# A change to a kernel

A Trainium2 kernel in Tile for eight cores. Each change is traced through the code before it is run; then its result is given, and at the end why.

## The inputs

From the reference program:

~~~python
D_MODEL = 2048
BATCH = 1
SEQ = 1024
DEPTH = 1
CHUNK = 64
EPS = 1e-6
D_A = D_MODEL // 2
A_HEADS = 8
A_DK = D_A // A_HEADS
A_DV = D_A // A_HEADS
D_B = D_MODEL // 2
CONV_W = 3
N_BRANCH = 2
IN_SIZES = (D_A, D_A, D_A, D_A, D_B, D_B, D_B, D_B)
IN_COLS = sum(IN_SIZES)
kernel_name = "hgrn2_shortconv_gated_hybrid"
_drawn_inputs = setup_float32
def setup_float32(seed: int = 0) -> dict:
    key = jax.random.key(0)
    ks = jax.random.split(key, 16)
    f32 = jnp.float32
    nrm = lambda k, shape, scale: (jax.random.normal(k, shape, f32) * scale)
    return {
        "x": nrm(ks[0], (BATCH, SEQ, D_MODEL), 1.0),
        "c": nrm(ks[1], (BATCH, D_MODEL), 1.0),
        "w_ada": nrm(ks[2], (DEPTH, D_MODEL, 3 * D_MODEL), D_MODEL ** -0.5),
        "b_ada": nrm(ks[3], (DEPTH, 3 * D_MODEL), 0.02),
        "g_pre": 1.0 + nrm(ks[4], (DEPTH, D_MODEL), 0.02),
        "w_in": nrm(ks[5], (DEPTH, D_MODEL, IN_COLS), D_MODEL ** -0.5),
        "lb_logits": nrm(ks[6], (DEPTH + 1, D_A), 0.1),
        "g_head_a": 1.0 + nrm(ks[7], (DEPTH, A_DV), 0.02),
        "conv_w": nrm(ks[8], (DEPTH, CONV_W, D_B), CONV_W ** -0.5),
        "conv_b": nrm(ks[9], (DEPTH, D_B), 0.02),
        "w_up_a": nrm(ks[10], (DEPTH, D_A, D_MODEL), D_A ** -0.5),
        "w_up_b": nrm(ks[11], (DEPTH, D_B, D_MODEL), D_B ** -0.5),
        "w_merge": nrm(ks[12], (DEPTH, D_MODEL, N_BRANCH * D_MODEL), D_MODEL ** -0.5),
        "b_merge": nrm(ks[13], (DEPTH, N_BRANCH * D_MODEL), 0.02),
        "w_o": nrm(ks[14], (DEPTH, D_MODEL, D_MODEL), D_MODEL ** -0.5),
        "g_post": 1.0 + nrm(ks[15], (DEPTH, D_MODEL), 0.02),
    }
def setup_float32(seed=0):
    import zlib
    import numpy as np
    out = dict(_drawn_inputs(seed))
    spreads = {}
    factors = {'g_pre': 3.018,
     'lb_logits': 3.998,
     'g_head_a': 64.0,
     'conv_b': 37.842,
     'b_merge': 8.0,
     'g_post': 14.766}
    for name, (base, spread) in spreads.items():
        noise = np.random.default_rng([zlib.crc32(name.encode()), seed]).standard_normal(out[name].shape)
        drawn = base * np.exp(spread * noise) if base else spread * noise
        out[name] = __import__('jax').numpy.asarray(drawn.astype(out[name].dtype))
    for name, factor in factors.items():
        out[name] = (out[name] * factor).astype(out[name].dtype)
    return out
def setup_inputs():
    return {k: jnp.asarray(v).astype(jnp.bfloat16) for k, v in setup_float32(0).items()}
~~~

## The kernel

This version passes the check below.

~~~python
from concourse import mybir
import concourse.bass as bass
from concourse.libnrt import ArmIdentity, get_fabric
from concourse.masks import make_identity
BF = mybir.dt.bfloat16
F32 = mybir.dt.float32
U16 = mybir.dt.uint16
A = mybir.AluOpType
AF = mybir.ActivationFunctionType
G = [list(range(8))]
EPS = 1e-6
D = 2048
KT = 16
def input_shard_spec():
    ax = ("core_a", "core_b", "hbm")
    return {
        "w_up_a": (None, None, ax),
        "w_up_b": (None, None, ax),
        "g_head_a": (None, None),
    }
def kernel(tc, ins, outs):
    nc = tc.nc
    out = outs[0]
    x = ins["x"][0]
    w_ada = ins["w_ada"][0]
    w_in = ins["w_in"][0]
    w_merge = ins["w_merge"][0]
    w_o = ins["w_o"][0]
    pid = nc.sync.partition_id()
    with tc.sbuf_pool(name="sb", bufs=1) as sb, tc.sbuf_pool(name="wk", bufs=1) as wk, \
            tc.psum_pool(name="ps", bufs=1) as pp:
        def slot(i, shape, name, dt=BF):
            return sb.tile(shape, dt, name=name, tag=f"t{i}")
        def big(name, shape=None, dt=F32):
            return pp.tile(shape or [128, 512], dt, name=name, tag="big", bufs=4)
        def tr(name, shape, dt):
            return pp.tile(shape, dt, name=name, tag="tr", bufs=2)
        def sc(name, shape, dt=F32):
            return pp.tile(shape, dt, name=name, tag="sc", bufs=1)
        def ob(name, shape, dt=F32):
            return pp.tile(shape, dt, name=name, tag="ob", bufs=1)
        nosync = mybir.DependencyInfo(mybir.DependencyClass.NoSync, mybir.DependencyReason.DATA)
        sync = mybir.DependencyInfo(mybir.DependencyClass.Sync, mybir.DependencyReason.DATA)
        last = {}
        def keep(key, one):
            if key in last:
                tc.add_manual_dep(one.ins, last[key].ins.name, nosync, reason="issue order")
            last[key] = one
            return one
        def ld(out, in_):
            return keep("ld", nc.sync.dma_start(out=out, in_=in_))
        def ln_exp_tables():
            tc.add_manual_dep(nc.scalar.preload_act_table_set("natural_log_exp_and_others").ins, last["act"].ins.name, nosync,
                              reason="table order")
        def act(*a, **k):
            return keep("act", nc.scalar.activation(*a, **k))
        last["act"] = nc.scalar.preload_act_table_set("natural_log_exp_and_others")
        vec = sb.tile([16, 128], BF, name="vec")
        vecb = sb.tile([16, 128], BF, name="vecb")
        vecc = sb.tile([4, 128], BF, name="vecc")
        xr = [slot(12, [128, D], "xr0"), slot(13, [128, D], "xr1"), slot(14, [128, D], "xr2"), slot(18, [128, D], "xr3")]
        nc.scalar.dma_start(out=vec[:, :], in_=ins["c"][0].rearrange("(r p) -> r p", p=128))
        for i in range(2):
            ld(xr[i][:], x[128 * i:128 * i + 128, :])
        ld(vecb[:, :], ins["g_pre"][0].rearrange("(r p) -> r p", p=128))
        ld(xr[2][0:32, :], x[256:512, :][bass.ds(pid * 32, 32), :])
        ada = [slot(j, [128, 4, 512], f"ada{j}") for j in range(4)]
        ada_v = w_ada.rearrange("(k p) e -> p k e", p=128)
        ld(ada[0][:], ada_v[:, 0:4, bass.ds(pid * 512, 512)])
        ld(vecc[:, :], ins["b_ada"][0][bass.ds(pid * 512, 512)].rearrange("(r p) -> r p", p=128))
        for j in range(1, 4):
            ld(ada[j][:], ada_v[:, 4 * j:4 * j + 4, bass.ds(pid * 512, 512)])
        for q in range(2):
            ld(xr[3][32 * q:32 * q + 32, :], x[256 * (q + 2):256 * (q + 3), :][bass.ds(pid * 32, 32), :])
        wm = [slot(8 + j, [128, 4, 2, 256], f"wm{j}") for j in range(4)]
        wm_v = w_merge.rearrange("(k p) (b e) -> p k b e", p=128, b=2)
        def after(load, event):
            tc.add_manual_dep(load.ins, event.ins.name, sync, reason="the exchange takes the DMA engines first")
            return load
        def load_wm(j, b):
            return ld(wm[j][:, :, b, :], wm_v[:, 4 * j:4 * j + 4, b, bass.ds(pid * 256, 256)])
        for j in range(2):
            load_wm(j, 0)
        vec2 = sb.tile([11, 128], BF, name="vec2")
        ld(vec2[0:2, :], ins["lb_logits"][:, bass.ds(pid * 128, 128)])
        ld(vec2[2:3, :], ins["g_head_a"][:, :])
        ld(vec2[3:6, :], ins["conv_w"][0][:, bass.ds(pid * 128, 128)])
        ld(vec2[6:7, :], ins["conv_b"][:, bass.ds(pid * 128, 128)])
        bm_src = ins["b_merge"][0].rearrange("(b c) -> b c", b=2)
        for b in range(2):
            ld(vec2[7 + 2 * b:9 + 2 * b, :], bm_src[b][bass.ds(pid * 256, 256)].rearrange("(r p) -> r p", p=128))
        ident = sb.tile([128, 128], BF, name="ident")
        make_identity(nc, ident[:])
        ones = sb.tile([128, 128], BF, name="ones")
        nc.gpsimd.memset(ones[:], 1.0)
        onef = wk.tile([128, 128], F32, name="onef", tag="b")
        nc.gpsimd.memset(onef[:], 1.0)
        eps = sb.tile([128, 1], F32, name="eps")
        nc.vector.memset(eps[:], EPS)
        def dv(one):
            return keep("dve", one)
        vps = sc("vps", [128, 16], BF)
        nc.tensor.transpose(vps[:], vec[:], ident[0:16, 0:16])
        Vc = sb.tile([128, 16], F32, name="Vc")
        dv(nc.vector.tensor_copy(Vc[:], vps[:]))
        ce = sb.tile([128, 16], F32, name="ce")
        act(ce[:], Vc[:], AF.Exp, scale=-1.0)
        cd = sb.tile([128, 16], F32, name="cd")
        dv(nc.vector.tensor_scalar(cd[:], ce[:], 1.0, None, A.add))
        cr = sb.tile([128, 16], F32, name="cr")
        dv(nc.vector.reciprocal(cr[:], cd[:]))
        cs = sb.tile([128, 16, 2], BF, name="cs")
        dv(nc.vector.tensor_tensor(cs[:, :, 0], cr[:], Vc[:], A.mult))
        c2 = sb.tile([128, 16], F32, name="c2")
        dv(nc.vector.tensor_tensor(c2[:], cr[:], Vc[:], A.mult))
        dv(nc.vector.tensor_tensor(cs[:, :, 1], c2[:], cs[:, :, 0], A.subtract))
        xT = [big(f"xT{j}", [128, 4, 256], BF) for j in range(4)]
        for i in range(2):
            for k in range(KT):
                nc.tensor.transpose(xT[k // 4][:, k % 4, 128 * i:128 * i + 128], xr[i][:, 128 * k:128 * k + 128], ident[:])
        dg = wk.tile([128, 4, 128], F32, name="dg", tag="lf")
        rps = sc("rps", [128, 352])
        Rt = wk.tile([128, 352], F32, name="Rt", tag="th")
        xR = sb.tile([128, KT, 256], F32, name="xR", tag="ys1")
        ss = [sb.tile([128, 1], F32, name=f"xss{i}") for i in range(4)]
        COL = [0, 128, 256, 288]
        ROWS = [128, 128, 32, 64]
        def sq(i):
            rows = ROWS[i]
            junk = slot(15 + i if i < 3 else 19, [128, D], f"junk{i}")
            if i != 1:
                act(junk[0:rows, :], xr[i][0:rows, :], AF.Square, accum_out=ss[i][0:rows, :])
            else:
                dv(nc.vector.scalar_tensor_tensor(junk[0:rows, :], xr[i][0:rows, :], 1.0, xr[i][0:rows, :],
                                                  A.mult, A.mult, accum_out=ss[i][0:rows, :]))
        def rstd(i):
            rows = ROWS[i]
            ln = sb.tile([128, 1], F32, name=f"xln{i}")
            act(ln[0:rows, :], ss[i][0:rows, :], AF.Ln, scale=1.0 / D, bias=eps[0:rows, :])
            rs = sb.tile([128, 1], F32, name=f"xrs{i}")
            act(rs[0:rows, :], ln[0:rows, :], AF.Exp, scale=-0.5)
            dv(nc.vector.tensor_scalar(dg[0:rows, i, 0:rows], ident[0:rows, 0:rows], rs[0:rows, 0:1], None, A.mult))
            return nc.tensor.matmul(rps[:, COL[i]:COL[i] + rows], onef[0:rows, :], dg[0:rows, i, 0:rows], start=True, stop=True,
                                    skip_group_check=True)
        xTo = [tr("xToA", [128, KT, 32], BF), tr("xToB", [128, KT, 64], BF)]
        xRo = [sb.tile([128, KT, 32], F32, name="xRoA", tag="ys0"), slot(15, [128, KT, 64], "xRoB", F32)]
        def own_t(i):
            rows = ROWS[2 + i]
            for k in range(KT):
                nc.tensor.transpose(xTo[i][:, k, :], xr[2 + i][0:rows, 128 * k:128 * k + 128], ident[0:rows, 0:rows])
        def own_r(i):
            lo, rows = COL[2 + i], ROWS[2 + i]
            dv(nc.vector.tensor_copy(Rt[:, lo:lo + rows], rps[:, lo:lo + rows]))
            dv(nc.vector.tensor_tensor(xRo[i][:], xTo[i][:], Rt[:, lo:lo + rows].unsqueeze(1).to_broadcast([128, KT, rows]),
                                       A.mult))
        sq(0)
        sq(1)
        rstd(0)
        rstd(1)
        dv(nc.vector.tensor_copy(Rt[:, 0:256], rps[:, 0:256]))
        own_t(0)
        sq(2)
        def xr_part(j):
            dv(nc.vector.tensor_tensor(xR[:, 4 * j:4 * j + 4, :], xT[j][:],
                                       Rt[:, 0:256].unsqueeze(1).to_broadcast([128, 4, 256]), A.mult))
        vpb = ob("vpb", [128, 16], BF)
        nc.tensor.transpose(vpb[:], vecb[:], ident[0:16, 0:16])
        V = sb.tile([128, 16], F32, name="V")
        dv(nc.vector.tensor_copy(V[:], vpb[:]))
        xr_part(0)
        xr_part(1)
        rstd(2)
        own_r(0)
        xr_part(2)
        xr_part(3)
        mps = ob("mps", [128, 4, 2])
        for k in range(KT):
            for c in range(4):
                nc.tensor.matmul(mps[:, c, :], ada[k // 4][:, k % 4, 128 * c:128 * c + 128], cs[:, k, :],
                                 start=(k == 0 and c == 0), stop=False, skip_group_check=True)
            if k == 0:
                for c in range(4):
                    nc.tensor.matmul(mps[:, c, 0:1], vecc[:], ident[0:4, c:c + 1], start=False, stop=False,
                                     skip_group_check=True)
        msb = sb.tile([128, 4, 2], F32, name="msb")
        keep("act", nc.scalar.copy(msb[:], mps[:]))
        mymod = sb.tile([128, 4], F32, name="mymod")
        mod_made = nc.gpsimd.tensor_tensor(mymod[:], msb[:, :, 0], msb[:, :, 1], A.add)
        mod = sb.tile([128, 8, 4], F32, name="mod")
        with tc.collective(replica_groups=G, shared_outs=[mod[:]], sems=2) as mc:
            recv, sent = mc.sems
            inc = mc.remote_dma_broadcast_einops(mod[:], mymod[:], remote_sem=recv, repeat="R p f -> S p R f", local_sem=sent)
            mc.wait_inc(recv, inc, acquire=[mod[:]])
        after(load_wm(2, 0), mod_made)
        load_wm(3, 0)
        for j in range(4):
            load_wm(j, 1)
        sq(3)
        warm = tr("warm", [128, 512], F32)
        for _ in range(12):
            nc.tensor.matmul(warm[:], ident[:], ada[3][:, 3, :], start=True, stop=True)
        modf = mod[:].rearrange("p r f -> p (r f)")
        gs = sb.tile([128, 16], F32, name="gs")
        dv(nc.vector.scalar_tensor_tensor(gs[:], modf[:, 16:32], 1.0, V[:], A.add, A.mult))
        hT = [sb.tile([128, 8, KT, 32], BF, name=f"hT{q}", tag=f"H{q}") for q in range(4)]
        h0v = hT[0][:].rearrange("p a b c -> p (a b c)").rearrange("p (k t) -> p k t", t=256)
        for k in range(KT):
            if k % 8 not in (1, 4, 6):
                dv(nc.vector.tensor_scalar(h0v[:, k, :], xR[:, k, :], gs[:, k:k + 1], modf[:, k:k + 1], A.mult, A.add))
            else:
                act(h0v[:, k, :], xR[:, k, :], AF.Identity, scale=gs[:, k:k + 1], bias=modf[:, k:k + 1])
        hown = sb.tile([128, 3, KT, 32], BF, name="hown", tag="xres")
        ht = sb.tile([128, KT, 32], F32, name="ht", tag="kz")
        nc.gpsimd.tensor_tensor(ht[:], xRo[0][:], gs[:].unsqueeze(2).to_broadcast([128, KT, 32]), A.mult)
        h_made = nc.gpsimd.tensor_tensor(hown[:, 0], ht[:], modf[:, 0:16].unsqueeze(2).to_broadcast([128, KT, 32]), A.add)
        mc.wait_inc(sent, nc.gpsimd.remote_dma_broadcast_local_sem_inc, acquire_for_writing=[mymod[:]], block_collective=True)
        def later():
            own_t(1)
            rstd(3)
            own_r(1)
            for k in range(KT):
                act(hown[:, 1:3, k, :], xRo[1][:, k, :].rearrange("p (q t) -> p q t", q=2), AF.Identity,
                    scale=gs[:, k:k + 1], bias=modf[:, k:k + 1])
        def send_h(qs):
            with tc.collective(replica_groups=G, shared_outs=[hT[q][:] for q in qs], sems=1) as cc:
                (recv,) = cc.sems
                inc = 0
                for q in qs:
                    inc += cc.remote_dma_broadcast_einops(hT[q][:], hown[:, q - 1], remote_sem=recv,
                                                          repeat="R p k t -> S p R k t")
                cc.wait_inc(recv, inc, acquire=[hT[q][:] for q in qs])
        send_h((1,))
        def hk(q, k):
            return h0v[:, k, :] if q == 0 else hT[q][:, :, k, :]
        pm = sb.tile([128, 128], F32, name="pm")
        nc.gpsimd.memset(pm[:], 0.0)
        for s in (-96, -64, -32, 0, 32, 64, 96):
            nc.gpsimd.affine_select(out=pm[:], in_=pm[:], compare_op=A.not_equal, fill=1.0, base=s,
                                    pattern=[[-1, 128]], channel_multiplier=1)
        cmask = sb.tile([128, 4, 128], BF, name="cmask")
        nc.gpsimd.memset(cmask[:], 1.0)
        nc.gpsimd.affine_select(out=cmask[:], in_=cmask[:], compare_op=A.is_ge, fill=0.0, base=0,
                                pattern=[[0, 4], [1, 128]], channel_multiplier=-1)
        nc.gpsimd.memset(cmask[0:64, :, 64:128], 0.0)
        smask = sb.tile([128, 512], BF, name="smask")
        nc.gpsimd.memset(smask[:], 1.0)
        nc.gpsimd.memset(smask[:].rearrange("p (c t) -> p c t", t=64)[:, :, 0:1], 0.0)
        at = sb.tile([128, 4, 128], BF, name="at")
        kz = sb.tile([128, 4, 2, 128], BF, name="kz", tag="kz")
        nc.gpsimd.memset(at[:], 0.0)
        nc.gpsimd.memset(kz[:], 0.0)
        u = sb.tile([128, 2 + 1024], BF, name="u")
        nc.gpsimd.memset(u[:, 0:2], 0.0)
        SEG = [1, 2, 5, 6, 0, 3, 4, 7]
        w_in_v = w_in.rearrange("(k p) e -> p k e", p=128)
        win = {}
        def load_win(n):
            s = SEG[n]
            win[s] = slot((n + 4) % 8, [128, KT, 128], f"win{s}")
            return ld(win[s][:], w_in_v[:, :, bass.ds(pid * 128 + s * 1024, 128)])
        after(load_win(0), h_made)
        for n in range(1, 8):
            load_win(n)
        wg = [slot(18 + j, [128, 8, 256], f"wg{j}") for j in range(2)]
        for j in range(2):
            ld(wg[j][:], ada_v[:, 8 * j:8 * j + 8, bass.ds(pid * 256 + 4096, 256)])
        wu = [slot(12, [128, 8, 256], "wua"), slot(13, [128, 8, 256], "wub")]
        for b, nm in enumerate(("w_up_a", "w_up_b")):
            ld(wu[b][:], ins[nm][0].rearrange("(k p) e -> p k e", p=128))
        bg = sb.tile([128, 256], BF, name="bg")
        ld(bg[:], ins["b_ada"][:, bass.ds(pid * 256 + 4096, 256)].to_broadcast([128, 256]))
        gpo = sb.tile([128, 256], BF, name="gpo")
        ld(gpo[:], ins["g_post"][:, bass.ds(pid * 256, 256)].to_broadcast([128, 256]))
        xres = sb.tile([128, 4, 512], BF, name="xres", tag="xres")
        xq = x.rearrange("(q r) c -> r q c", q=4)
        for g in range(4):
            ld(xres[32 * g:32 * g + 32, :, :], xq[bass.ds(pid * 32, 32), :, 512 * g:512 * g + 512])
        wo_slots = [14, 16, 17, 19, 15, 18, 4, 5, 6, 7, 0, 1, 2, 3, 8, 9]
        wo = []
        def load_wo(lo, hi):
            for k in range(lo, hi):
                t = slot(wo_slots[k], [128, D], f"wo{k}")
                ld(t[:], w_o[128 * k:128 * k + 128, :])
                wo.append(t)
        ys = [sb.tile([128, 8, 2, 512], BF, name=f"ys{h}", tag=f"ys{h}") for h in range(2)]
        Sst = [sb.tile([128, 128], F32, name=f"S{i}") for i in range(2)]
        def proj(h, s, name):
            ps = big(f"{name}{h}")
            for qq in range(2):
                for k in range(KT):
                    nc.tensor.matmul(ps[:, 256 * qq:256 * qq + 256], win[s][:, k, :], hk(2 * h + qq, k),
                                     start=(k == 0), stop=(k == KT - 1))
            return ps
        def w5(name, dt=F32, tag=None):
            return wk.tile([128, 512], dt, name=name, tag=tag or name)
        def c3(ap):
            return ap.rearrange("p (c t) -> p c t", t=64)
        def merge(h, hook=None):
            ps = {(b, c): big(f"mps{b}{c}") for b in range(2) for c in range(2)}
            for qq in range(2):
                for b in range(2):
                    for k in range(KT):
                        for c in range(2):
                            nc.tensor.matmul(ps[b, c][:, 256 * qq:256 * qq + 256], wm[k // 4][:, k % 4, b, 128 * c:128 * c + 128],
                                             hk(2 * h + qq, k), start=(k == 0), stop=(k == KT - 1))
                    if hook is not None and qq == 0 and b == 0:
                        hook()
                    if qq == 1:
                        for c in range(2):
                            t = wk.tile([128, 512], BF, name=f"mg{h}{b}{c}")
                            yield t, ps[b, c], b, c
        mg = {}
        def merge_tanh(h, t, ps, b, c):
            act(t[:], ps[:], AF.Tanh, scale=0.5, bias=bmh[:, 2 * b + c:2 * b + c + 1])
            mg[h, b, c] = t
        def half(h, hook=None):
            fps = proj(h, 1, "f")
            th = w5("th")
            act(th[:], fps[:], AF.Tanh, scale=0.5)
            ln_exp_tables()
            ips = proj(h, 2, "i")
            if hook is not None:
                hook()
            lf = w5("lf")
            act(lf[:], th[:], AF.Ln, scale=h1[:, 0:1], bias=h2[:, 0:1])
            iT = w5("iT", BF)
            nc.scalar.copy(iT[:], ips[:])
            b = w5("b")
            nc.vector.tensor_tensor_scan(b[:], smask[:], lf[:], 0.0, A.mult, A.add)
            kk = w5("kk")
            nc.vector.tensor_scalar(kk[:], th[:], nh1[:, 0:1], h1[:, 0:1], A.mult, A.add)
            bm = w5("bm")
            nc.vector.tensor_tensor(c3(bm[:]), c3(b[:]), c3(b[:])[:, :, 31:32].to_broadcast([128, 8, 64]), A.subtract)
            bl = w5("bl")
            nc.vector.tensor_tensor(c3(bl[:]), c3(b[:])[:, :, 63:64].to_broadcast([128, 8, 64]), c3(b[:]), A.subtract)
            E4 = bl
            act(E4[:], bl[:], AF.Exp)
            E2 = w5("E2", tag="lf")
            act(E2[:], bm[:], AF.Exp, scale=-1.0)
            E1 = bm
            act(E1[:], bm[:], AF.Exp)
            E3 = b
            act(E3[:], b[:], AF.Exp)
            ko = w5("ko", BF)
            nc.vector.tensor_tensor(ko[:], kk[:], E4[:], A.mult)
            kr = w5("kr", BF)
            nc.vector.tensor_tensor(kr[:], kk[:], E2[:], A.mult)
            cps = proj(h, 5, "cc")
            cc_ = w5("cc_", tag="cv")
            nc.scalar.copy(cc_[:], cps[:])
            vt = tr("vt", [128, 4, 128], BF)
            for p in range(4):
                nc.tensor.transpose(vt[:, p, :], iT[:, 128 * p:128 * p + 128], ident[:])
            v = wk.tile([128, 4, 128], BF, name="v")
            nc.vector.tensor_copy(v[:], vt[:])
            vbp = proj(h, 6, "vb")
            o0 = 2 + 512 * h
            nc.vector.tensor_tensor(u[:, o0:o0 + 512], vbp[:], cc_[:], A.mult)
            kt_ = tr("kt_", [128, 4, 128], BF)
            for p in range(4):
                nc.tensor.transpose(kt_[:, p, :], ko[:, 128 * p:128 * p + 128], ident[:])
            nc.vector.tensor_copy(kz[0:64, :, 0, :], kt_[0:64])
            nc.vector.tensor_copy(kz[64:128, :, 1, :], kt_[64:128])
            cv = w5("cv")
            nc.scalar.activation(cv[:], u[:, o0:o0 + 512], AF.Identity, scale=cw[:, 2:3], bias=cw[:, 3:4])
            cv1 = cv
            nc.vector.scalar_tensor_tensor(cv1[:], u[:, o0 - 1:o0 + 511], cw[:, 1:2], cv[:], A.mult, A.add)
            cv2 = cv
            nc.vector.scalar_tensor_tensor(cv2[:], u[:, o0 - 2:o0 + 510], cw[:, 0:1], cv1[:], A.mult, A.add)
            qps = proj(h, 0, "q")
            qr = w5("qr", BF)
            nc.vector.tensor_tensor(qr[:], qps[:], E1[:], A.mult)
            qi = w5("qi", BF)
            nc.vector.tensor_tensor(qi[:], qps[:], E3[:], A.mult)
            Sb = wk.tile([128, 8, 128], BF, name="Sb")
            if h == 0:
                nc.vector.memset(Sst[0][:], 0.0)
            for g2 in range(2):
                ds = tr(f"ds{g2}", [128, 4, 128], F32)
                for c in range(4):
                    p = 2 * g2 + c // 2
                    nc.tensor.matmul(ds[:, c, :], kz[:, p, c % 2, :], v[:, p, :], start=True, stop=True)
                for c in range(4):
                    n = 4 * g2 + c
                    cur, nxt = Sst[n % 2], Sst[(n + 1) % 2]
                    if not (h == 0 and n == 0):
                        nc.scalar.copy(Sb[:, n, :], cur[:])
                    nc.vector.scalar_tensor_tensor(nxt[:], cur[:], E3[:, 64 * n + 63:64 * n + 64], ds[:, c, :], A.mult, A.add)
            zps = proj(h, 3, "z")
            tz = w5("tz")
            act(tz[:], zps[:], AF.Tanh, scale=0.5)
            zs = tz
            nc.vector.scalar_tensor_tensor(zs[:], tz[:], 1.0, zps[:], A.add, A.mult)
            scp = sc("scp", [128, 4, 128])
            for p in range(4):
                nc.tensor.matmul(scp[:, p, :], kr[:, 128 * p:128 * p + 128], qr[:, 128 * p:128 * p + 128], start=True, stop=True)
            nc.vector.copy_predicated(at[:], cmask[:].bitcast(U16), scp[:])
            bps = proj(h, 4, "bb")
            cb = cv2
            nc.vector.tensor_tensor(cb[:], bps[:], cv2[:], A.mult)
            op = ob("op", [128, 512])
            for p in range(4):
                first = h == 0 and p == 0
                nc.tensor.matmul(op[:, 128 * p:128 * p + 128], v[:, p, :], at[:, p, :], start=True, stop=False,
                                 skip_group_check=True)
                for e in range(2):
                    n = 2 * p + e
                    if first and e == 0:
                        continue
                    nc.tensor.matmul(op[:, 64 * n:64 * n + 64], Sb[:, n, :], qi[:, 64 * n:64 * n + 64], start=False,
                                     stop=True, skip_group_check=True)
            o2 = w5("o2", BF, tag="iT")
            nc.scalar.activation(o2[:], op[:], AF.Square)
            zbp = proj(h, 7, "zb")
            y = wk.tile([128, 2, 512], BF, name="y")
            tzb = w5("tzb")
            act(tzb[:], zbp[:], AF.Tanh, scale=0.5)
            ssp = sc("ssp", [128, 512])
            nc.tensor.matmul(ssp[:], ones[:], o2[:], start=True, stop=True)
            ln_exp_tables()
            ln = w5("rs")
            act(ln[:], ssp[:], AF.Ln, scale=1.0 / 128, bias=eps[:, 0:1])
            zbs = tzb
            nc.vector.scalar_tensor_tensor(zbs[:], tzb[:], 1.0, zbp[:], A.add, A.mult)
            rs = ln
            act(rs[:], ln[:], AF.Exp, scale=-0.5)
            nc.vector.tensor_tensor(y[:, 1, :], cb[:], zbs[:], A.mult)
            on = rs
            nc.vector.scalar_tensor_tensor(on[:], op[:], gh[:, 0:1], rs[:], A.mult, A.mult)
            nc.vector.tensor_tensor(y[:, 0, :], on[:], zs[:], A.mult)
            with tc.collective(replica_groups=G, shared_outs=[ys[h][:]], sems=1) as cc:
                (recv,) = cc.sems
                inc = cc.remote_dma_broadcast_einops(ys[h][:], y[:], remote_sem=recv, repeat="R p b t -> S p R b t")
                cc.wait_inc(recv, inc, acquire=[ys[h][:]])
        held = list(merge(0, later))
        send_h((2, 3))
        vps2 = sc("vps2", [128, 11], BF)
        nc.tensor.transpose(vps2[:], vec2[:], ident[0:11, 0:11])
        V2 = sb.tile([128, 11], F32, name="V2")
        dv(nc.vector.tensor_copy(V2[:], vps2[:]))
        lbd = sb.tile([128, 1], F32, name="lbd")
        dv(nc.vector.tensor_tensor(lbd[:], V2[:, 0:1], V2[:, 1:2], A.subtract))
        lbt = sb.tile([128, 1], F32, name="lbt")
        bmh = sb.tile([128, 4], F32, name="bmh")
        dv(nc.vector.tensor_scalar(bmh[:], V2[:, 7:11], 0.5, None, A.mult))
        for one in held:
            merge_tanh(0, *one)
        act(lbt[:], lbd[:], AF.Tanh, scale=0.5)
        h1 = sb.tile([128, 1], F32, name="h1")
        dv(nc.vector.tensor_scalar(h1[:], lbt[:], -0.25, 0.25, A.mult, A.add))
        nh1 = sb.tile([128, 1], F32, name="nh1")
        dv(nc.vector.tensor_scalar(nh1[:], lbt[:], 0.25, -0.25, A.mult, A.add))
        h2 = sb.tile([128, 1], F32, name="h2")
        dv(nc.vector.tensor_scalar(h2[:], lbt[:], 0.25, 0.75, A.mult, A.add))
        gh = sb.tile([128, 1], F32, name="gh")
        dv(nc.vector.tensor_scalar(gh[:], V2[:, 2:3], 0.5, None, A.mult))
        cw = sb.tile([128, 4], F32, name="cw")
        dv(nc.vector.tensor_scalar(cw[:], V2[:, 3:7], 0.5, None, A.mult))
        half(0)
        csb = wk.tile([128, KT, 32], BF, name="csb", tag="qr")
        nc.vector.tensor_copy(csb[:], cs[:, :, 0:1].to_broadcast([128, KT, 32]))
        gps = big("gps", [128, 256])
        for k in range(KT):
            g = k % 4
            nc.tensor.matmul(gps[32 * g:32 * g + 32, :], csb[:, k, :], wg[k // 8][:, k % 8, :], start=(k < 4), stop=(k >= 12),
                             tile_position=(0, 32 * g))
        gsum = wk.tile([128, 256], F32, name="gsum", tag="kk")
        nc.scalar.copy(gsum[:], gps[:])
        gp = sb.tile([128, 512], BF, name="gp")
        def gate2():
            gpt = big("gpt", [128, 256])
            nc.tensor.matmul(gpt[:], pm[:], gsum[:], start=True, stop=True)
            ga = wk.tile([128, 256], F32, name="ga", tag="tz")
            nc.vector.tensor_tensor(ga[:], gpt[:], bg[:], A.add)
            gb = wk.tile([128, 256], BF, name="gb", tag="tzb")
            nc.vector.scalar_tensor_tensor(gb[:], ga[:], 0.5, gpo[:], A.mult, A.mult)
            gall = slot(18, [128, 8, 256], "gall")
            with tc.collective(replica_groups=G, shared_outs=[gall[:]], sems=1) as cc:
                (recv,) = cc.sems
                inc = cc.remote_dma_broadcast_einops(gall[:], gb[:], remote_sem=recv, repeat="R p f -> S p R f")
                cc.wait_inc(recv, inc, acquire=[gall[:]])
            gallf = gall[:].rearrange("p r f -> p (r f)")
            for g in range(4):
                nc.vector.tensor_copy(gp[32 * g:32 * g + 32, :], gallf[32 * g:32 * g + 32, 512 * g:512 * g + 512])
        load_wo(0, 5)
        half(1, gate2)
        load_wo(5, 14)
        for one in merge(1):
            merge_tanh(1, *one)
        load_wo(14, 16)
        rr = [sb.tile([128, 8, 2, 32], BF, name=f"rr{q}") for q in range(4)]
        for h in range(2):
            for qq in range(2):
                q = 2 * h + qq
                mt = wk.tile([128, 8, 2, 32], BF, name="mt", tag=("qr", "qi", "y", "Sb")[q])
                for c in range(2):
                    part = []
                    for b in range(2):
                        ps = big("ups", [128, 256])
                        for k in range(8):
                            nc.tensor.matmul(ps[:], wu[b][:, k, 128 * c:128 * c + 128], ys[h][:, k, b, 256 * qq:256 * qq + 256],
                                             start=(k == 0), stop=(k == 7))
                        t = wk.tile([128, 256], F32, name=f"pp{b}", tag=("kk", "bl")[b])
                        nc.vector.scalar_tensor_tensor(t[:], mg[h, b, c][:, 256 * qq:256 * qq + 256], 1.0, ps[:], A.add, A.mult)
                        part.append(t)
                    nc.vector.tensor_tensor(mt[:, :, c, :], part[0][:].rearrange("p (s t) -> p s t", t=32),
                                            part[1][:].rearrange("p (s t) -> p s t", t=32), A.add)
                with tc.collective(replica_groups=G, shared_outs=[rr[q][:]], sems=1) as cc:
                    (recv,) = cc.sems
                    inc = cc.remote_dma_broadcast_einops(rr[q][:], mt[:], remote_sem=recv, rearrange="R p S c t -> S p R c t")
                    cc.wait_inc(recv, inc, acquire=[rr[q][:]])
        ln_exp_tables()
        place = {ArmIdentity(k, n=128).logical: ArmIdentity(k, n=128).pa for k in range(128)}
        fabric = get_fabric()
        def to_first(cc, recv, rv, q):
            for arm in tc.SwitchCoreId([mybir.EngineType.Pool, mybir.EngineType.SP], n=128):
                rank = arm.logical % 8
                first = place[arm.logical - rank]
                def mask(pa_):
                    return fabric.get_dma_mask(pa_.rid, int(pa_.se_id), first.rid, int(first.se_id))
                if rank == 0 and q == 0:
                    cc.wait_entry_barrier(synchronizes=[])
                if rank != 0:
                    cc.remote_dma(rv[:, rank, :], rv[:, 0, :], remote_sem=recv, pid=first.pnc, routing_id=first.rid,
                                  dma_engine_mask=mask(arm.pa))
                if rank == 0:
                    cc.wait_inc(recv, sum(bin(mask(place[arm.logical + r])).count("1") for r in range(1, 8)),
                                acquire=[rv[:, 1:8, :]])
                    for g in range(4):
                        nc.sync.dma_start(
                            out=out[0, 256 * q:256 * q + 256, 512 * g:512 * g + 512].rearrange("(r t) c -> t r c", t=32),
                            in_=rv[32 * g:32 * g + 32, :, :])
        def wproj(q, ps, lo, hi):
            for k in range(lo, hi):
                for g in range(4):
                    one = nc.tensor.matmul(ps[32 * g:32 * g + 32, :], rr[q][:, k // 2, k % 2, :],
                                           wo[k][:, 512 * g:512 * g + 512],
                                           start=(k == 0), stop=(k == KT - 1), tile_position=(0, 32 * g))
            return one
        def finish(q, ps, behind):
            jk = w5("jk", BF, tag="iT")
            ss = wk.tile([128, 1], F32, name="oss")
            act(jk[:], ps[:], AF.Square, accum_out=ss[:])
            pg = w5("pg", tag=("th", "lf")[q % 2])
            nc.vector.tensor_tensor(pg[:], ps[:], gp[:], A.mult)
            tot = sc("tot", [128, 1])
            mm = nc.tensor.matmul(tot[:], pm[:], ss[:], start=True, stop=True)
            if behind is not None:
                tc.add_manual_dep(mm.ins, behind.ins.name, nosync, reason="issue order")
            ln = wk.tile([128, 1], F32, name="oln")
            act(ln[:], tot[:], AF.Ln, scale=0.25 / D, bias=eps[:, 0:1])
            rs = wk.tile([128, 1], F32, name="ors")
            act(rs[:], ln[:], AF.Exp, scale=-0.5)
            nc.vector.scalar_tensor_tensor(rvs[q][:, 0, :], pg[:], rs[:, 0:1], xres[:, q, :], A.mult, A.add)
            to_first(cc, cc.sems[q], rvs[q], q)
        rvs = [sb.tile([128, 8, 512], BF, name=f"rv{q}", tag=f"H{q}") for q in range(4)]
        with tc.collective(replica_groups=G, shared_outs=[rv[:] for rv in rvs], sems=4) as cc:
            held = None
            for q in range(4):
                ps = big("wps")
                one = wproj(q, ps, 0, 6)
                if held is not None:
                    finish(q - 1, held, one)
                wproj(q, ps, 6, KT)
                held = ps
            finish(3, held, None)
~~~

## The check

Each version is built for the chip and then run in the instruction-level simulator with its race detector on. The run must end, and the outputs must be finite and agree with the reference within bounds. A version can fail by a data race, a semaphore race, a deadlock, NaN or inf, wrong values, a read of memory that it has not written, or a refusal by the build. The simulator fills memory that was never written with NaN and refuses most reads of bytes that still belong to an earlier tile. Tile gives a tile its slot at its first write; tiles of one tag take their slots in the order in which the code first writes them, while other ready work may be reordered; a deadlock over slots is found when the kernel is built. The race detector takes semaphore waits and drains, with what follows from them, as order. Queue order serves between TensorE's matmuls and transposes, except in the row-tile case below; on another engine it does not order a compute instruction's write after an earlier compute instruction's read, whatever the distance. It also counts as data races, when nothing orders them, two engines on one PSUM bank and 32-partition quadrant, reads included; two matmuls from different row tiles of one tiling mode into one bank and quadrant; and two Pool instructions in which different Q7 cores both read or both write the same 16 partitions, the cores being counted from each operand's start partition. A wait on an engine's compute instruction covers its earlier compute instructions. Most reads of SBUF or PSUM bytes last written under another tensor's name are refused, padding included.

## Change 1, to the kernel above

~~~diff
--- before.py
+++ after.py
@@ -58,20 +58,19 @@
         vec = sb.tile([16, 128], BF, name="vec")
         vecb = sb.tile([16, 128], BF, name="vecb")
         vecc = sb.tile([4, 128], BF, name="vecc")
-        xr = [slot(12, [128, D], "xr0"), slot(13, [128, D], "xr1"), slot(14, [128, D], "xr2"), slot(18, [128, D], "xr3")]
+        xr = [slot(12, [128, D], "xr0"), slot(13, [128, D], "xr1"), slot(14, [128, 512], "xr2"), slot(18, [128, D], "xr3")]
         nc.scalar.dma_start(out=vec[:, :], in_=ins["c"][0].rearrange("(r p) -> r p", p=128))
         for i in range(2):
             ld(xr[i][:], x[128 * i:128 * i + 128, :])
         ld(vecb[:, :], ins["g_pre"][0].rearrange("(r p) -> r p", p=128))
-        ld(xr[2][0:32, :], x[256:512, :][bass.ds(pid * 32, 32), :])
         ada = [slot(j, [128, 4, 512], f"ada{j}") for j in range(4)]
         ada_v = w_ada.rearrange("(k p) e -> p k e", p=128)
         ld(ada[0][:], ada_v[:, 0:4, bass.ds(pid * 512, 512)])
         ld(vecc[:, :], ins["b_ada"][0][bass.ds(pid * 512, 512)].rearrange("(r p) -> r p", p=128))
         for j in range(1, 4):
             ld(ada[j][:], ada_v[:, 4 * j:4 * j + 4, bass.ds(pid * 512, 512)])
-        for q in range(2):
-            ld(xr[3][32 * q:32 * q + 32, :], x[256 * (q + 2):256 * (q + 3), :][bass.ds(pid * 32, 32), :])
+        for g in range(4):
+            ld(xr[2][32 * g:32 * g + 32, :], x[256:512, 512 * g:512 * g + 512][bass.ds(pid * 32, 32), :])
         wm = [slot(8 + j, [128, 4, 2, 256], f"wm{j}") for j in range(4)]
         wm_v = w_merge.rearrange("(k p) (b e) -> p k b e", p=128, b=2)
         def after(load, event):
@@ -81,6 +80,8 @@
             return ld(wm[j][:, :, b, :], wm_v[:, 4 * j:4 * j + 4, b, bass.ds(pid * 256, 256)])
         for j in range(2):
             load_wm(j, 0)
+        for q in range(2):
+            ld(xr[3][32 * q:32 * q + 32, :], x[256 * (q + 2):256 * (q + 3), :][bass.ds(pid * 32, 32), :])
         vec2 = sb.tile([11, 128], BF, name="vec2")
         ld(vec2[0:2, :], ins["lb_logits"][:, bass.ds(pid * 128, 128)])
         ld(vec2[2:3, :], ins["g_head_a"][:, :])
@@ -97,6 +98,13 @@
         nc.gpsimd.memset(onef[:], 1.0)
         eps = sb.tile([128, 1], F32, name="eps")
         nc.vector.memset(eps[:], EPS)
+        pm = sb.tile([128, 128], F32, name="pm")
+        nc.gpsimd.memset(pm[:], 0.0)
+        for s in (-96, -64, -32, 0, 32, 64, 96):
+            nc.gpsimd.affine_select(out=pm[:], in_=pm[:], compare_op=A.not_equal, fill=1.0, base=s,
+                                    pattern=[[-1, 128]], channel_multiplier=1)
+        pmb = sb.tile([128, 128], BF, name="pmb")
+        nc.gpsimd.tensor_copy(pmb[:], pm[:])
         def dv(one):
             return keep("dve", one)
         vps = sc("vps", [128, 16], BF)
@@ -119,15 +127,16 @@
             for k in range(KT):
                 nc.tensor.transpose(xT[k // 4][:, k % 4, 128 * i:128 * i + 128], xr[i][:, 128 * k:128 * k + 128], ident[:])
         dg = wk.tile([128, 4, 128], F32, name="dg", tag="lf")
-        rps = sc("rps", [128, 352])
-        Rt = wk.tile([128, 352], F32, name="Rt", tag="th")
+        rps = sc("rps", [128, 449])
+        Rt = wk.tile([128, 448], F32, name="Rt", tag="th")
         xR = sb.tile([128, KT, 256], F32, name="xR", tag="ys1")
         ss = [sb.tile([128, 1], F32, name=f"xss{i}") for i in range(4)]
-        COL = [0, 128, 256, 288]
-        ROWS = [128, 128, 32, 64]
+        COL = [0, 128, 256, 384]
+        ROWS = [128, 128, 128, 64]
+        junks = [slot((15, 16, 17, 16)[i], [128, 512 if i == 2 else D], f"junk{i}") for i in range(4)]
         def sq(i):
             rows = ROWS[i]
-            junk = slot(15 + i if i < 3 else 19, [128, D], f"junk{i}")
+            junk = junks[i]
             if i != 1:
                 act(junk[0:rows, :], xr[i][0:rows, :], AF.Square, accum_out=ss[i][0:rows, :])
             else:
@@ -136,30 +145,43 @@
         def rstd(i):
             rows = ROWS[i]
             ln = sb.tile([128, 1], F32, name=f"xln{i}")
-            act(ln[0:rows, :], ss[i][0:rows, :], AF.Ln, scale=1.0 / D, bias=eps[0:rows, :])
+            total = ss[i]
+            if i == 2:
+                total = rps[:, 448:449]
+                pe(nc.tensor.matmul(total, pm[:], ss[2][:], start=True, stop=True, skip_group_check=True))
+                fill(2)
+            act(ln[0:rows, :], total[0:rows, :], AF.Ln, scale=1.0 / D, bias=eps[0:rows, :])
             rs = sb.tile([128, 1], F32, name=f"xrs{i}")
             act(rs[0:rows, :], ln[0:rows, :], AF.Exp, scale=-0.5)
             dv(nc.vector.tensor_scalar(dg[0:rows, i, 0:rows], ident[0:rows, 0:rows], rs[0:rows, 0:1], None, A.mult))
-            return nc.tensor.matmul(rps[:, COL[i]:COL[i] + rows], onef[0:rows, :], dg[0:rows, i, 0:rows], start=True, stop=True,
-                                    skip_group_check=True)
-        xTo = [tr("xToA", [128, KT, 32], BF), tr("xToB", [128, KT, 64], BF)]
+            mm = nc.tensor.matmul(rps[:, COL[i]:COL[i] + rows], onef[0:rows, :], dg[0:rows, i, 0:rows], start=True, stop=True,
+                                  skip_group_check=True)
+            if i >= 2:
+                pe(mm)
+        def pe(one):
+            return keep("pe", one)
+        xTo = [tr("xToA", [128, 4, 128], BF), tr("xToB", [128, KT, 64], BF)]
         xRo = [sb.tile([128, KT, 32], F32, name="xRoA", tag="ys0"), slot(15, [128, KT, 64], "xRoB", F32)]
         def own_t(i):
             rows = ROWS[2 + i]
-            for k in range(KT):
-                nc.tensor.transpose(xTo[i][:, k, :], xr[2 + i][0:rows, 128 * k:128 * k + 128], ident[0:rows, 0:rows])
+            for k in range(4 if i == 0 else KT):
+                pe(nc.tensor.transpose(xTo[i][:, k, :], xr[2 + i][0:rows, 128 * k:128 * k + 128], ident[0:rows, 0:rows]))
         def own_r(i):
             lo, rows = COL[2 + i], ROWS[2 + i]
             dv(nc.vector.tensor_copy(Rt[:, lo:lo + rows], rps[:, lo:lo + rows]))
-            dv(nc.vector.tensor_tensor(xRo[i][:], xTo[i][:], Rt[:, lo:lo + rows].unsqueeze(1).to_broadcast([128, KT, rows]),
-                                       A.mult))
+            if i == 0:
+                dv(nc.vector.tensor_tensor(xRo[0][:].rearrange("p (g j) t -> p g j t", g=4),
+                                           xTo[0][:].rearrange("p j (g t) -> p g j t", g=4),
+                                           Rt[:, lo:lo + 128].rearrange("p (g t) -> p g t", g=4).unsqueeze(2)
+                                           .to_broadcast([128, 4, 4, 32]), A.mult))
+            else:
+                dv(nc.vector.tensor_tensor(xRo[1][:], xTo[1][:],
+                                           Rt[:, lo:lo + rows].unsqueeze(1).to_broadcast([128, KT, rows]), A.mult))
         sq(0)
         sq(1)
         rstd(0)
         rstd(1)
         dv(nc.vector.tensor_copy(Rt[:, 0:256], rps[:, 0:256]))
-        own_t(0)
-        sq(2)
         def xr_part(j):
             dv(nc.vector.tensor_tensor(xR[:, 4 * j:4 * j + 4, :], xT[j][:],
                                        Rt[:, 0:256].unsqueeze(1).to_broadcast([128, 4, 256]), A.mult))
@@ -167,21 +189,18 @@
         nc.tensor.transpose(vpb[:], vecb[:], ident[0:16, 0:16])
         V = sb.tile([128, 16], F32, name="V")
         dv(nc.vector.tensor_copy(V[:], vpb[:]))
-        xr_part(0)
-        xr_part(1)
-        rstd(2)
-        own_r(0)
-        xr_part(2)
-        xr_part(3)
+        for j in range(4):
+            xr_part(j)
         mps = ob("mps", [128, 4, 2])
         for k in range(KT):
             for c in range(4):
-                nc.tensor.matmul(mps[:, c, :], ada[k // 4][:, k % 4, 128 * c:128 * c + 128], cs[:, k, :],
+                one = nc.tensor.matmul(mps[:, c, :], ada[k // 4][:, k % 4, 128 * c:128 * c + 128], cs[:, k, :],
                                  start=(k == 0 and c == 0), stop=False, skip_group_check=True)
             if k == 0:
                 for c in range(4):
                     nc.tensor.matmul(mps[:, c, 0:1], vecc[:], ident[0:4, c:c + 1], start=False, stop=False,
                                      skip_group_check=True)
+        pe(one)
         msb = sb.tile([128, 4, 2], F32, name="msb")
         keep("act", nc.scalar.copy(msb[:], mps[:]))
         mymod = sb.tile([128, 4], F32, name="mymod")
@@ -195,10 +214,16 @@
         load_wm(3, 0)
         for j in range(4):
             load_wm(j, 1)
-        sq(3)
-        warm = tr("warm", [128, 512], F32)
-        for _ in range(12):
-            nc.tensor.matmul(warm[:], ident[:], ada[3][:, 3, :], start=True, stop=True)
+        warm = big("warm")
+        def fill(n):
+            for _ in range(n):
+                pe(nc.tensor.matmul(warm[:], ident[:], ada[3][:, 3, :], start=True, stop=True))
+        own_t(0)
+        sq(2)
+        fill(2)
+        rstd(2)
+        fill(2)
+        own_r(0)
         modf = mod[:].rearrange("p r f -> p (r f)")
         gs = sb.tile([128, 16], F32, name="gs")
         dv(nc.vector.scalar_tensor_tensor(gs[:], modf[:, 16:32], 1.0, V[:], A.add, A.mult))
@@ -210,11 +235,13 @@
             else:
                 act(h0v[:, k, :], xR[:, k, :], AF.Identity, scale=gs[:, k:k + 1], bias=modf[:, k:k + 1])
         hown = sb.tile([128, 3, KT, 32], BF, name="hown", tag="xres")
-        ht = sb.tile([128, KT, 32], F32, name="ht", tag="kz")
+        ht = wk.tile([128, KT, 32], F32, name="ht", tag="bm")
         nc.gpsimd.tensor_tensor(ht[:], xRo[0][:], gs[:].unsqueeze(2).to_broadcast([128, KT, 32]), A.mult)
         h_made = nc.gpsimd.tensor_tensor(hown[:, 0], ht[:], modf[:, 0:16].unsqueeze(2).to_broadcast([128, KT, 32]), A.add)
         mc.wait_inc(sent, nc.gpsimd.remote_dma_broadcast_local_sem_inc, acquire_for_writing=[mymod[:]], block_collective=True)
-        def later():
+        def later(mm):
+            last["pe"] = mm
+            sq(3)
             own_t(1)
             rstd(3)
             own_r(1)
@@ -232,11 +259,6 @@
         send_h((1,))
         def hk(q, k):
             return h0v[:, k, :] if q == 0 else hT[q][:, :, k, :]
-        pm = sb.tile([128, 128], F32, name="pm")
-        nc.gpsimd.memset(pm[:], 0.0)
-        for s in (-96, -64, -32, 0, 32, 64, 96):
-            nc.gpsimd.affine_select(out=pm[:], in_=pm[:], compare_op=A.not_equal, fill=1.0, base=s,
-                                    pattern=[[-1, 128]], channel_multiplier=1)
         cmask = sb.tile([128, 4, 128], BF, name="cmask")
         nc.gpsimd.memset(cmask[:], 1.0)
         nc.gpsimd.affine_select(out=cmask[:], in_=cmask[:], compare_op=A.is_ge, fill=0.0, base=0,
@@ -246,7 +268,7 @@
         nc.gpsimd.memset(smask[:], 1.0)
         nc.gpsimd.memset(smask[:].rearrange("p (c t) -> p c t", t=64)[:, :, 0:1], 0.0)
         at = sb.tile([128, 4, 128], BF, name="at")
-        kz = sb.tile([128, 4, 2, 128], BF, name="kz", tag="kz")
+        kz = sb.tile([128, 4, 2, 128], BF, name="kz")
         nc.gpsimd.memset(at[:], 0.0)
         nc.gpsimd.memset(kz[:], 0.0)
         u = sb.tile([128, 2 + 1024], BF, name="u")
@@ -301,10 +323,10 @@
                 for b in range(2):
                     for k in range(KT):
                         for c in range(2):
-                            nc.tensor.matmul(ps[b, c][:, 256 * qq:256 * qq + 256], wm[k // 4][:, k % 4, b, 128 * c:128 * c + 128],
+                            one = nc.tensor.matmul(ps[b, c][:, 256 * qq:256 * qq + 256], wm[k // 4][:, k % 4, b, 128 * c:128 * c + 128],
                                              hk(2 * h + qq, k), start=(k == 0), stop=(k == KT - 1))
                     if hook is not None and qq == 0 and b == 0:
-                        hook()
+                        hook(one)
                     if qq == 1:
                         for c in range(2):
                             t = wk.tile([128, 512], BF, name=f"mg{h}{b}{c}")
@@ -464,12 +486,15 @@
             g = k % 4
             nc.tensor.matmul(gps[32 * g:32 * g + 32, :], csb[:, k, :], wg[k // 8][:, k % 8, :], start=(k < 4), stop=(k >= 12),
                              tile_position=(0, 32 * g))
-        gsum = wk.tile([128, 256], F32, name="gsum", tag="kk")
-        nc.scalar.copy(gsum[:], gps[:])
+        ghi = wk.tile([128, 256], BF, name="ghi", tag="kk")
+        nc.scalar.copy(ghi[:], gps[:])
+        glo = wk.tile([128, 256], BF, name="glo", tag="qi")
+        nc.vector.tensor_tensor(glo[:], gps[:], ghi[:], A.subtract)
         gp = sb.tile([128, 512], BF, name="gp")
         def gate2():
             gpt = big("gpt", [128, 256])
-            nc.tensor.matmul(gpt[:], pm[:], gsum[:], start=True, stop=True)
+            nc.tensor.matmul(gpt[:], pmb[:], ghi[:], start=True, stop=False)
+            nc.tensor.matmul(gpt[:], pmb[:], glo[:], start=False, stop=True)
             ga = wk.tile([128, 256], F32, name="ga", tag="tz")
             nc.vector.tensor_tensor(ga[:], gpt[:], bg[:], A.add)
             gb = wk.tile([128, 256], BF, name="gb", tag="tzb")
@@ -512,55 +537,76 @@
         ln_exp_tables()
         place = {ArmIdentity(k, n=128).logical: ArmIdentity(k, n=128).pa for k in range(128)}
         fabric = get_fabric()
-        def to_first(cc, recv, rv, q):
+        def to_first(cc, recv, rv, q, lo, n):
+            def rows(g):
+                return out[0, 256 * q:256 * q + 256, 512 * g + lo:512 * g + lo + n].rearrange("(r t) c -> t r c", t=32)
             for arm in tc.SwitchCoreId([mybir.EngineType.Pool, mybir.EngineType.SP], n=128):
                 rank = arm.logical % 8
                 first = place[arm.logical - rank]
                 def mask(pa_):
                     return fabric.get_dma_mask(pa_.rid, int(pa_.se_id), first.rid, int(first.se_id))
-                if rank == 0 and q == 0:
-                    cc.wait_entry_barrier(synchronizes=[])
                 if rank != 0:
                     cc.remote_dma(rv[:, rank, :], rv[:, 0, :], remote_sem=recv, pid=first.pnc, routing_id=first.rid,
                                   dma_engine_mask=mask(arm.pa))
                 if rank == 0:
+                    if q == 0:
+                        cc.wait_entry_barrier(synchronizes=[])
+                    own = 0
+                    if q == 3:
+                        own = 1
+                        for g in range(4):
+                            nc.sync.dma_start(out=rows(g)[:, 0:1, :], in_=rv[32 * g:32 * g + 32, 0:1, :])
                     cc.wait_inc(recv, sum(bin(mask(place[arm.logical + r])).count("1") for r in range(1, 8)),
                                 acquire=[rv[:, 1:8, :]])
                     for g in range(4):
-                        nc.sync.dma_start(
-                            out=out[0, 256 * q:256 * q + 256, 512 * g:512 * g + 512].rearrange("(r t) c -> t r c", t=32),
-                            in_=rv[32 * g:32 * g + 32, :, :])
-        def wproj(q, ps, lo, hi):
+                        nc.sync.dma_start(out=rows(g)[:, own:8, :], in_=rv[32 * g:32 * g + 32, own:8, :])
+        def wproj(q, ps, lo, hi, c0=0, n=512):
             for k in range(lo, hi):
                 for g in range(4):
                     one = nc.tensor.matmul(ps[32 * g:32 * g + 32, :], rr[q][:, k // 2, k % 2, :],
-                                           wo[k][:, 512 * g:512 * g + 512],
+                                           wo[k][:, 512 * g + c0:512 * g + c0 + n],
                                            start=(k == 0), stop=(k == KT - 1), tile_position=(0, 32 * g))
             return one
-        def finish(q, ps, behind):
-            jk = w5("jk", BF, tag="iT")
-            ss = wk.tile([128, 1], F32, name="oss")
+        def fv(one):
+            return keep("fin", one)
+        def gather(q, ps, c0=0):
+            n = ps.shape[-1]
+            jk = wk.tile([128, n], BF, name="jk", tag="iT")
+            ss = wk.tile([128, 1], F32, name="oss", tag=f"oss{c0}")
             act(jk[:], ps[:], AF.Square, accum_out=ss[:])
-            pg = w5("pg", tag=("th", "lf")[q % 2])
-            nc.vector.tensor_tensor(pg[:], ps[:], gp[:], A.mult)
+            pg = wk.tile([128, n], F32, name="pg", tag=("th", "lf")[(q + (c0 > 0)) % 2])
+            fv(nc.vector.tensor_tensor(pg[:], ps[:], gp[:, c0:c0 + n], A.mult))
+            return ss, pg, c0, n
+        def finish(q, parts, behind):
             tot = sc("tot", [128, 1])
-            mm = nc.tensor.matmul(tot[:], pm[:], ss[:], start=True, stop=True)
-            if behind is not None:
-                tc.add_manual_dep(mm.ins, behind.ins.name, nosync, reason="issue order")
+            for i, (ss, _, _, _) in enumerate(parts):
+                mm = nc.tensor.matmul(tot[:], pm[:], ss[:], start=(i == 0), stop=(i == len(parts) - 1))
+                if behind is not None:
+                    tc.add_manual_dep(mm.ins, behind.ins.name, nosync, reason="issue order")
             ln = wk.tile([128, 1], F32, name="oln")
             act(ln[:], tot[:], AF.Ln, scale=0.25 / D, bias=eps[:, 0:1])
             rs = wk.tile([128, 1], F32, name="ors")
             act(rs[:], ln[:], AF.Exp, scale=-0.5)
-            nc.vector.scalar_tensor_tensor(rvs[q][:, 0, :], pg[:], rs[:, 0:1], xres[:, q, :], A.mult, A.add)
-            to_first(cc, cc.sems[q], rvs[q], q)
-        rvs = [sb.tile([128, 8, 512], BF, name=f"rv{q}", tag=f"H{q}") for q in range(4)]
-        with tc.collective(replica_groups=G, shared_outs=[rv[:] for rv in rvs], sems=4) as cc:
+            for i, (_, pg, c0, n) in enumerate(parts):
+                rv = rvs[q + i]
+                fv(nc.vector.scalar_tensor_tensor(rv[:, 0, :], pg[:], rs[:, 0:1], xres[:, q, c0:c0 + n], A.mult, A.add))
+                to_first(cc, cc.sems[q + i], rv, q, c0, n)
+        rvs = [sb.tile([128, 8, 512 if u_ < 3 else 256], BF, name=f"rv{u_}", tag=("H0", "H1", "H2", "H3", "ys0")[u_])
+               for u_ in range(5)]
+        with tc.collective(replica_groups=G, shared_outs=[rv[:] for rv in rvs], sems=5) as cc:
             held = None
-            for q in range(4):
+            for q in range(3):
                 ps = big("wps")
                 one = wproj(q, ps, 0, 6)
                 if held is not None:
                     finish(q - 1, held, one)
                 wproj(q, ps, 6, KT)
-                held = ps
-            finish(3, held, None)
+                held = [gather(q, ps)]
+            halves = []
+            for i in range(2):
+                ps = big(f"wph{i}", [128, 256])
+                one = wproj(3, ps, 0, KT, 256 * i, 256)
+                if i == 0:
+                    finish(2, held, one)
+                halves.append(gather(3, ps, 256 * i))
+            finish(3, halves, None)
~~~

### Trace

**Step 1. The hunks in order.**
- `xr[2]` becomes `[128, 512]` on t14, filled by four loads (32 partitions each). The `xr[3]` loads move behind the first two `wm` loads.
- `pm` is built early on Pool, and `pmb` (bf16) is new.
- `rps` grows to 449 columns and `Rt` to 448. `COL`/`ROWS` change, and the junk tiles take t15, t16, t17, t16.
- `rstd(2)` sums over partitions by a `pm` matmul into `rps[:, 448:449]`. A `pe` chain and `fill` appear, and `xTo[0]` becomes `[128, 4, 128]`.
- `own_t(0)`, `sq(2)`, `rstd(2)` and `own_r(0)` move behind the `mod` exchange. `warm` moves from `tr` to `big`.
- `ht` moves to wk tag `bm`. `later(mm)` now holds `sq(3)`.
- `gsum` is split into `ghi` (tag `kk`) and `glo` (tag `qi`).
- The tail has five `rv` tiles and five semaphores, quarter 3 goes in two column halves, and the entry barrier line moves.

**Step 2. Layout of the own rows.** Partition 32g+t of `xr[2]` holds row 256+32·pid+t, columns 512g to 512g+511. The four loads (g=0..3) write all 128 partitions and 512 columns. `own_t(0)`, k=0..3, gives `xTo[0][p, j, 32g+t]` = column 512g+128j+p, which is k-block 4g+j. `own_r(0)` writes `"p (g j) t -> p g j t"` from `"p j (g t) -> p g j t"`: for g=2, j=1, block 9, column 1024+128+p. That agrees. `Rt` is read as (g, 1→4, t), so each row's factor meets its own t. Each operand has three free dims after the partition; the Trainium skill's SBUF page describes a 4-D step/count layout with the channel count kept apart, and the Vector scalar-operand page gives tensor-tensor three 3-D patterns. Three free dims fit.

**Step 3. Is the row sum complete?** `sq(2)` accumulates 512 columns on each of 128 partitions. `pm` holds ones where p−i is a multiple of 32, so the matmul adds the four g parts and repeats the total in every block. `Ln` scales by 1/2048. `dg[:, 2, :]` is 128 wide, and `onef` of 128 rows spreads it to `rps[:, 256:384]`. Quarter pair 3 uses 384:448 and the total uses 448; 449·4 = 1796 bytes fit one bank.

**Step 4. Does the start flag at column 448 harm other columns of `rps`?** The PSUM page says that flag clears bits, not data. Every group in `rps` is a single matmul, so nothing later accumulates there. Columns 0:256 were copied to `Rt` earlier, and each later write is followed by its own read. The ACT read of column 448 and the next PE write are linked through `ln`, `rs` and `dg`; Tile orders the rest of the bank.

**Step 5. Names and first writes.** `pe` is defined before the first `rstd` call, and `fill` before `rstd(2)`; calls 0 and 1 reach neither. `pm`, once written after `rstd`, is now memset and selected on Pool before its first PE read, and `pmb` before `gate2`. Both span all partitions from 0, so each Q7 core keeps its own rows. `one` after the `mps` loop is k=15, c=3. `hook(one)` passes a matmul only in `merge`; `half` still calls `hook()` without arguments, which suits `gate2`.

**Step 6. Could slots cycle?** `warm` is the fifth `big` tile and takes a slot once an `xT` is released by `xr_part`. Its last write is the `fill(2)` before `own_r(0)`, so the four `mps` tiles of `merge` find slots. On t16, `junk1` ends with `sq(1)`, long before `sq(3)`. On t18, `wg[0]` waits for `sq(3)` and `own_t(1)`. Those need `mm`, `h0v`, and `wm` and `xr[3]` loads that precede `wg` in the `ld` chain; no arrow returns. `win` on slot 3 waits for `fill`, also earlier. `hown` still leaves before `xres`, whose load stands behind `wg`; `send_h((2, 3))` needs no load past that point. `ht` in `bm` is finished before `half` writes `bm`.

**Step 7. The gate split.** `ghi` is written by ACT; `glo` on DVE reads `ghi`, so the two reads of `gps` are ordered. The matmuls use start true, then false, into one bank. `half(1)` writes `kk` and `qi` after its hook, so tag order holds. High plus low bf16 keeps about 16 bits.

**Step 8. Tail indices.** Quarter 3, part i, uses `rvs[3+i]`, `cc.sems[3+i]` and columns 256i. `wproj` reads `wo[k][:, 512*g + c0 ...]`, and the stores go to `512 * g + lo`. `gp` and `xres` use the same c0. All 512 columns per g are covered once. `tot` takes two matmuls, start on the first and stop on the second, adding both halves' squares before `Ln`.

**Step 9. Tail tags and chains.** `pg` uses th, lf, th, lf, th; gather(3, 256) follows `finish(2)`, which ends the former th tile. `oss0` is reused only after the preceding `finish`. The "fin" and "act" chains follow code order: gather 0, finish 0, gather 1, and so on to finish 2, gather 3a, gather 3b, finish 3. `behind` for finish 2 is the last matmul of the first half, which needs nothing from finish 2.

**Step 10. Exchange safety.** The fifth `rv` (4 KiB) sits on ys0, whose former tile is last read by the h=0 up-projection. It is listed in `shared_outs`, so it is covered like the H tiles. The barrier line was already for rank 0 and q 0, and comes before the same first wait; nothing is lost. In q=3, rank 0 stores slice 0 before the wait; only its own DVE writes that slice, while peers write 1 to 7. The later store takes 1:8, so no DRAM row is written twice. Each semaphore has one wait with the mask-bit total of seven senders. How `remote_dma` counts at 256 columns is not printed; the partition count and masks are the same.

**Step 11. Space.** At 32-byte padding, sb: slots 81920, H 32768, ys 32768, `xres` 4096, `rr` 4096, the masks, `at`, `kz` and `u` 7200, `pm`+`pmb` 768, the `bg`/`gpo`/`gp`/`Sst` group 3072, small tiles 2976: 169664. wk: ten 2048-byte tags 20480, bf16 tags 10240, `mg` 8192, small 128: 39040. The sum of 208704 is below about 212,800.

**Step 12. Forecast.** No fault is left standing. The riskiest new access is the early store of `rv[32 * g:32 * g + 32, 0:1, :]` beside incoming peer writes, closed by the disjoint slices: peers write only 1 to 7. Remaining doubt lies in the 3-dim broadcast operand and unprinted collective checks. The version is expected to pass.

Verdict before the run: it passes the check (chance of passing: 83 in 100).

### Result

The version passed the check.

## Why change 1 passed

A near version deadlocked:

~~~text
concourse.bass_interp.DeadlockException: Deadlock detected!
Tile vps2_640 (needed by I-641, InstMatmult from kernel.py::459) is waiting for a slot of tag 'sc' of pool 'ps' (bufs=1); all of that tag's slots are held by rps_233.
Tile f0_664 (needed by I-665, InstMatmult from kernel.py::312) is waiting for a slot of tag 'big' of pool 'ps' (bufs=4); all of that tag's slots are held by mps00_457, mps01_458, mps10_459, mps11_460.
Tile wg0_436 (needed by I-438, InstDMACopy from kernel.py::51) is waiting for a slot of tag 't18' of pool 'sb' (bufs=1); all of that tag's slots are held by xr3_112.
[cut]
~~~

From that version to this one:

~~~diff
--- before.py
+++ after.py
@@ -134,7 +134,8 @@
         COL = [0, 128, 256, 384]
         ROWS = [128, 128, 128, 64]
+        junks = [slot((15, 16, 17, 16)[i], [128, 512 if i == 2 else D], f"junk{i}") for i in range(4)]
         def sq(i):
             rows = ROWS[i]
-            junk = slot(15 + i if i < 3 else 19, [128, 512 if i == 2 else D], f"junk{i}")
+            junk = junks[i]
             if i != 1:
                 act(junk[0:rows, :], xr[i][0:rows, :], AF.Square, accum_out=ss[i][0:rows, :])
~~~

The easiest place to break was the scratch tile of `sq(3)`, which `later(mm)` now calls from inside `merge(0, later)`. By then the code has already written the `wg` loads. The line that keeps it right is `slot((15, 16, 17, 16)[i], ...)`: `junk3` goes on t16, after `junk1` and before `wo1`.

In the near version `15 + i if i < 3 else 19` put `junk3` on t19, which is also the tag of `wg[1]` (`18 + j`). The rule, as the check above states it, is that tiles of one tag are first written in code order. So `junk3` waits for `wg[1]`, `wg[1]` follows `wg[0]` in the `ld` chain, and `wg[0]` waits on t18 for `xr3`, which `sq(3)` must still read. That closes the cycle.

The message names `wg0` waiting on t18 held by `xr3`. The other two lines follow: `rps` stays held for `rstd(3)`, and the `mps00` to `mps11` tiles wait for `merge_tanh`, whose `bmh` needs `vps2`.

Since a slot is given at first write, the decisive edit is 19 to 16: creating the list early moves no first write, though the two were not run apart. The deadlock is found at build, so nothing reaches a chip.

The trace in hindsight. The forecast was right. Step 6 decided it: it puts `junk1` and the scratch of `sq(3)` on t16, makes `wg[0]` on t18 wait for `sq(3)` and `own_t(1)`, and finds that "no arrow returns". It does not name t19, where `wg[1]` would have closed the loop. The recount agrees: 1796 bytes in `rps`, 169664 + 39040 = 208704 bytes against about 212,800, and `pg` tags th, lf, th, lf, th. Under this check the pass settles the doubts of steps 10 and 12 on the count at 256 columns, which rested on unprinted behaviour, the three-dim broadcast operand and the unprinted collective checks.

To carry over. When a change moves a call later in the code, list the tag of every tile it first writes, scratch included, against tiles first written in between. A scratch tile queued behind a load that waits for the scratch's own input is a slot cycle.
